# A change to a kernel

A Trainium2 kernel in Tile. Each change is traced through the code before it is run; then its result is given, and at the end why.

## The inputs

From the reference program:

~~~python
D_MODEL = 1024
BATCH = 1
SEQ = 256
DEPTH = 2
GRID_W = 64
CTX_LEN = 256
HEAD_DIM = 64
NA_HEADS = 8
NA_WIN_R = 8
NA_WIN_C = 16
NA_QBLK_C = 16
NA_KBAND_C = 32
FN_GROUPS = 8
FN_GROUP_DIM = 64
WA_HEADS = 8
WA_KV_HEADS = 2
WA_WINDOW = 128
WA_BLOCK = 128
D_FF = 2816
N_BRANCH = 3
N_MOD = 9
ROPE_BASE = 10000.0
EPS = 1e-6
NEG_INF = -1e30
NA_W = NA_HEADS * HEAD_DIM
FN_W = FN_GROUPS * FN_GROUP_DIM
WA_QW = WA_HEADS * HEAD_DIM
WA_KVW = WA_KV_HEADS * HEAD_DIM
BRANCH_W = NA_W
O_NA_K = NA_W
O_NA_V = 2 * NA_W
O_FN = 3 * NA_W
O_WA_Q = O_FN + FN_W
O_WA_K = O_WA_Q + WA_QW
O_WA_V = O_WA_K + WA_KVW
O_GATE = O_WA_V + WA_KVW
P_IN = O_GATE + N_BRANCH * D_MODEL
kernel_name = "hybrid_natten_fnet_swa_prefix_dit"
_drawn_inputs = setup_inputs
def setup_inputs(seed: int = 0) -> dict:
    key = jax.random.key(seed)
    ks = jax.random.split(key, 19)
    D = D_MODEL
    def nrm(k, shape, scale):
        return jax.random.normal(k, shape, jnp.float32) * scale
    return {
        "x": nrm(ks[0], (BATCH, SEQ, D), 1.0),
        "c": nrm(ks[1], (BATCH, D), 1.0),
        "ctx": nrm(ks[2], (BATCH, CTX_LEN, D), 1.0),
        "c_ctx": nrm(ks[3], (D,), 1.0),
        "w_ada": nrm(ks[4], (DEPTH, D, N_MOD * D), D ** -0.5),
        "b_ada": nrm(ks[5], (DEPTH, N_MOD * D), 0.02),
        "g_ffn1": 1.0 + nrm(ks[6], (DEPTH, D), 0.02),
        "ffn1_w13": nrm(ks[7], (DEPTH, D, 2 * D_FF), D ** -0.5),
        "ffn1_w2": nrm(ks[8], (DEPTH, D_FF, D), D_FF ** -0.5),
        "g_mix": 1.0 + nrm(ks[9], (DEPTH, D), 0.02),
        "w_in": nrm(ks[10], (DEPTH, D, P_IN), D ** -0.5),
        "na_bias": nrm(ks[11], (DEPTH, NA_HEADS, 2 * NA_WIN_R - 1, 2 * NA_WIN_C - 1), 0.1),
        "wa_sink": nrm(ks[12], (DEPTH, WA_HEADS), 1.0),
        "w_br": nrm(ks[13], (DEPTH, N_BRANCH, BRANCH_W, D), BRANCH_W ** -0.5),
        "w_out": nrm(ks[14], (DEPTH, D, D), D ** -0.5),
        "g_ffn2": 1.0 + nrm(ks[15], (DEPTH, D), 0.02),
        "ffn2_w13": nrm(ks[16], (DEPTH, D, 2 * D_FF), D ** -0.5),
        "ffn2_w2": nrm(ks[17], (DEPTH, D_FF, D), D_FF ** -0.5),
        "g_final": 1.0 + nrm(ks[18], (D,), 0.02),
    }
def setup_inputs(seed=0):
    import zlib
    import numpy as np
    out = dict(_drawn_inputs(seed))
    spreads = {}
    factors = {'g_ffn1': 4.955,
     'g_mix': 5.431,
     'na_bias': 8.0,
     'wa_sink': 8.0,
     'g_ffn2': 5.591,
     'g_final': 2.904}
    for name, (base, spread) in spreads.items():
        noise = np.random.default_rng([zlib.crc32(name.encode()), seed]).standard_normal(out[name].shape)
        drawn = base * np.exp(spread * noise) if base else spread * noise
        out[name] = jnp.asarray(drawn.astype(out[name].dtype))
    for name, factor in factors.items():
        out[name] = (out[name] * factor).astype(out[name].dtype)
    return out
~~~

## The kernel

This version passes the check below.

~~~python
from contextlib import ExitStack
import numpy as np
import concourse.bass as bass
from concourse import mybir
F32 = mybir.dt.float32
F32R = mybir.dt.float32r
AF = mybir.ActivationFunctionType
ALU = mybir.AluOpType
PSUM = bass.MemoryType.PSUM
D = 1024
KD = D // 128
DEPTH = 2
NLAT = 256
NCTX = 256
NT = NLAT + NCTX
DFF = 2816
KH = DFF // 2 // 128
HD = 64
GRID_W = 64
ROWS = NLAT // GRID_W
WIN_R = 8
WIN_C = 16
WINDOW = 128
O_NA_Q, O_NA_K, O_NA_V, O_FN, O_WA_Q, O_WA_K, O_WA_V, O_GATE = (
    0, 512, 1024, 1536, 2048, 2560, 2688, 2816)
EPS = 1e-6
NEG = -1e30
SUB = 8
N_SUB = 424
N_ACT = 60
TAIL = 3
FOLD = (1, 2, 3)
EARLY_GATES = 6, 12
DUES = [[0.76, 0.237, 2.231, 2.747, 2.824, 1.036, 0.573, 0.572, 1, 7.458],
        [0.8, 0.9, 1.044, 1.349, 1.9, 0.994, 0.21, 0.494, 2, 5.963]]
class Weights:
    def __init__(self, nc, src, raw_p, w_p):
        self.nc, self.src, self.raw_p, self.w_p = nc, src, raw_p, w_p
        self.order, self.pos = [], 0
        self.loaded = self.n_hi = self.n_lo = 0
        self.raw, self.hi, self.lo = {}, {}, {}
        self.on_tile = None
        self.lo_engine = nc.vector
        self.ahead = 1
    def load_to(self, n):
        while self.loaded < min(n, N_SUB):
            t = self.raw_p.tile([128, SUB * 128], F32, tag="raw", name="raw")
            self.nc.sync.dma_start(out=t, in_=self.src[self.loaded])
            self.raw[self.loaded] = t
            self.loaded += 1
    def hi_to(self, n):
        while self.n_hi < min(n, N_SUB):
            i = self.n_hi
            self.load_to(i + 1)
            wh = self.w_p.tile([128, SUB * 128], F32R, tag="w", name="wh")
            self.nc.scalar.activation(out=wh, in_=self.raw[i], func=AF.Copy)
            self.hi[i] = wh
            self.n_hi += 1
    def lo_to(self, n):
        while self.n_lo < min(n, N_SUB):
            i = self.n_lo
            self.hi_to(i + 1)
            wl = self.w_p.tile([128, SUB * 128], F32R, tag="w", name="wl")
            self.lo_engine.tensor_tensor(out=wl, in0=self.raw.pop(i), in1=self.hi[i].bitcast(F32), op=ALU.subtract)
            self.lo[i] = wl
            self.n_lo += 1
    def align(self, n):
        while self.pos % n:
            self.next(None)
    def next(self, key, width=1):
        n, o = divmod(self.pos, SUB)
        assert o + width <= SUB
        if o == 0:
            self.hi.pop(n - 1, None)
            self.lo.pop(n - 1, None)
            self.lo_to(n + 1)
            self.hi_to(n + 1 + self.ahead)
            self.load_to(self.n_lo + 5)
        elif o == SUB // 2:
            self.lo_to(n + 1 + self.ahead)
        if self.on_tile and o % self.tile_step == 2:
            self.on_tile()
        self.order.append((key, width))
        self.pos += width
        s = slice(o * 128, (o + width) * 128)
        return self.hi[n][:, s], self.lo[n][:, s]
class Background:
    def __init__(self, em):
        self.em = em
        self.steps, self.at = [], 0
        self.done = {(0, 0), (0, 1)}
        self.loads, self.tiles, self.n_loaded = [], {}, 0
        for l in range(DEPTH):
            for g in range(9):
                if (l, g) in self.done:
                    continue
                nv = 2 if (l == 0 or g < 5) else 1
                for j in range(KD):
                    self.loads.append((l, g, j))
                    for v in range(nv):
                        self.steps.append((self._sum, (l, g, j, v, len(self.loads) - 1)))
                self.steps.append((self._fin, (l, g, nv)))
    def load_to(self, n):
        em = self.em
        while self.n_loaded < min(n, len(self.loads)):
            t = em.raw_p.tile([128, D], F32, tag="ada", name="ada", bufs=2)
            em.nc.sync.dma_start(out=t, in_=em.d["w_ada"][self.loads[self.n_loaded]])
            self.tiles[self.n_loaded] = t
            self.n_loaded += 1
    def _sum(self, l, g, j, v, i):
        self.load_to(i + 1)
        self.em.ada_sum(self.tiles[i], l, g, j, v)
        if self.steps[self.at][0] != self._sum or self.steps[self.at][1][4] != i:
            self.tiles.pop(i)
            self.load_to(i + 3)
        return True
    def _fin(self, l, g, nv):
        self.em.ada_finish(l, g, slice(0, nv), slice(0, KD))
        self.done.add((l, g))
    def step(self, n):
        while n > 0 and self.at < len(self.steps):
            f, a = self.steps[self.at]
            self.at += 1
            if f(*a):
                n -= 1
    def need(self, l, g):
        while (l, g) not in self.done:
            self.step(1)
class Norm:
    def __init__(self, em, l, g, n, ready=None):
        self.em, self.l, self.g, self.n, self.ready = em, l, g, n, ready
        self.r, self.sums, self.u, self.hn = {}, {}, {}, {}
        self.work, self.at, self.late = {}, 0, lambda: None
        vs = range(n // 256)
        self.order = [(v, k) for v in vs for k in range(KD)]
    def stage1(self, *vs):
        em, nc = self.em, self.em.nc
        ps = em.ps()
        n = 2 * len(vs)
        for i in range(n):
            s = slice(vs[0] * 256 + i * 128, vs[0] * 256 + (i + 1) * 128)
            nc.tensor.matmul(ps[:, i:i + 1], lhsT=em.ssq[:, s], rhs=em.mean, start=True, stop=em.sq7 is None)
            if em.sq7 is not None:
                nc.tensor.matmul(ps[:, i:i + 1], lhsT=em.sq7[:, s], rhs=em.mean, start=False, stop=True)
        t, r = em.small(), em.small()
        nc.vector.tensor_scalar(out=t[:, :n], in0=ps[:, :n], scalar1=EPS, scalar2=None, op0=ALU.add)
        nc.vector.reciprocal(out=r[:, :n], in_=t[:, :n])
        s = em.small()
        nc.scalar.activation(out=s[:, :n], in_=r[:, :n], func=AF.Sqrt)
        for i, v in enumerate(vs):
            self.sums[v] = s[:, 2 * i:2 * i + 2]
    def stage2(self, *vs):
        em = self.em
        ps = em.ps()
        for i, v in enumerate(vs):
            for j in range(2):
                c = slice(i * 256 + j * 128, i * 256 + (j + 1) * 128)
                em.nc.tensor.matmul(ps[:, c], lhsT=self.sums[v][:, j:j + 1].to_broadcast([128, 128]),
                                    rhs=em.ident, start=True, stop=True)
            self.r[v] = ps[:, i * 256:(i + 1) * 256]
    def _step(self, t):
        em, nc = self.em, self.em.nc
        sh, sc = em.mod[self.l, 3 * self.g], em.mod[self.l, 3 * self.g + 1]
        if t < len(self.order):
            v, k = self.order[t]
            s = slice(v * 256, (v + 1) * 256)
            if v == 0:
                self.u[k] = (em.act(), em.act())
            hs = em.tmp()[:, :256]
            nc.vector.scalar_tensor_tensor(out=hs, in0=self.r[v], scalar=sc[:, v, k:k + 1], in1=em.h[k][:, s],
                                           op0=ALU.mult, op1=ALU.mult)
            nc.scalar.activation(out=self.u[k][0][:, s], in_=hs, func=AF.Identity, bias=sh[:, v, k:k + 1])
            self.work[t] = hs
        if 0 <= t - 1 < len(self.order):
            v, k = self.order[t - 1]
            s = slice(v * 256, (v + 1) * 256)
            hi, lo = self.u[k]
            nc.vector.scalar_tensor_tensor(out=lo[:, s], in0=self.work.pop(t - 1), scalar=sh[:, v, k:k + 1],
                                           in1=hi[:, s].bitcast(F32), op0=ALU.add, op1=ALU.subtract)
    def _first(self, k):
        em, nc = self.em, self.em.nc
        hn, u32 = em.tmp(), em.tmp()
        nc.gpsimd.tensor_tensor(out=hn, in0=em.h[k], in1=self.first_r, op=ALU.mult)
        sh, sc = em.mod[self.l, 3 * self.g], em.mod[self.l, 3 * self.g + 1]
        hi, lo = self.u[k] = em.act(), em.act()
        for out in (hi, u32):
            for v in range(2):
                s = slice(v * 256, (v + 1) * 256)
                nc.scalar.activation(out=out[:, s], in_=hn[:, s], func=AF.Identity,
                                     scale=sc[:, v, k:k + 1], bias=sh[:, v, k:k + 1])
        self.late = lambda: (nc.vector if k % 2 else nc.gpsimd).tensor_tensor(
            out=lo, in0=u32, in1=hi.bitcast(F32), op=ALU.subtract)
    def chunks(self, k):
        if self.ready:
            while self.at < min(k + 2, KD):
                late = self.late
                self._first(self.at)
                late()
                self.at += 1
                if self.at + 1 < KD:
                    self.ready(self.at + 1)
            if self.at == KD:
                self.late()
                self.late = lambda: None
            return
        while self.at < min(k + 2, len(self.order) + 1):
            if self.at < len(self.order):
                v, c = self.order[self.at]
                self.em.bg.need(self.l, 3 * self.g + 1)
                if v not in self.r:
                    self.stage1(v)
                    self.stage2(v)
            self._step(self.at)
            self.at += 1
    def all(self):
        return [self.u[k] for k in range(KD)]
class Emit:
    def __init__(self, ctx, tc, d):
        self.tc, self.nc, self.d = tc, tc.nc, d
        pool = lambda name, bufs, **k: ctx.enter_context(tc.tile_pool(name=name, bufs=bufs, **k))
        self.const = pool("const", 1)
        self.act_p = pool("act", N_ACT)
        self.raw_p = pool("raw", 5)
        self.w_p = pool("w", 8)
        self.mod_p = pool("mod", 2)
        self.sm_p = pool("sm", 4)
        self.ps_p = pool("ps", 8, space=PSUM)
        self.W = Weights(self.nc, d["ws"], self.raw_p, self.w_p)
        self.mod = {}
    def ps(self):
        return self.ps_p.tile([128, 512], F32, tag="ps", name="ps")
    def act(self):
        return self.act_p.tile([128, NT], F32R, tag="act", name="act")
    def tmp(self):
        return self.act_p.tile([128, NT], F32, tag="act", name="tmp")
    def small(self, n=4):
        return self.sm_p.tile([128, n], F32, tag="sm", name="sm", bufs=16)
    def mm3(self, ps, w, x, start, stop):
        mm = self.nc.tensor.matmul
        mm(ps, lhsT=w[0], rhs=x[0], start=start, stop=False)
        mm(ps, lhsT=w[0], rhs=x[1], start=False, stop=False)
        mm(ps, lhsT=w[1], rhs=x[0], start=False, stop=stop)
    def split(self, src, dst, scale=None):
        nc = self.nc
        hi, lo = dst
        if scale is None:
            nc.scalar.activation(out=hi, in_=src, func=AF.Copy)
            nc.vector.tensor_tensor(out=lo, in0=src, in1=hi.bitcast(F32), op=ALU.subtract)
        else:
            nc.scalar.activation(out=hi, in_=src, func=AF.Copy, scale=scale)
            nc.vector.scalar_tensor_tensor(out=lo, in0=src, scalar=scale, in1=hi.bitcast(F32),
                                           op0=ALU.mult, op1=ALU.subtract)
    def ada_sum(self, w, l, g, j, v, half=None):
        if (l, g) not in self.mod:
            self.mod[l, g] = self.mod_p.tile([128, 2, KD], F32, tag=f"mod{g}", name=f"mod{g}")
        m = self.mod[l, g][:, v, j:j + 1]
        ks = slice(0, D) if half is None else slice(half * 512, half * 512 + 512)
        self.nc.vector.tensor_tensor_reduce(out=self.dump[:, ks], in0=w, in1=self.silu_row[:, v, ks], scale=1.0,
                                            scalar=m if half else 0.0, op0=ALU.mult, op1=ALU.add, accum_out=m)
    def ada_finish(self, l, g, vs, js, src=None):
        nc = self.nc
        m = self.mod[l, g][:, vs, js]
        b = self.b_ada[:, l, g, js][:, None, :].to_broadcast(list(m.shape))
        nc.vector.tensor_tensor(out=m, in0=m if src is None else src, in1=b, op=ALU.add)
        if g in (1, 4, 7):
            gain = self.gains[:, l, g // 3, js][:, None, :].to_broadcast(list(m.shape))
            nc.vector.scalar_tensor_tensor(out=m, in0=m, scalar=1.0, in1=gain, op0=ALU.add, op1=ALU.mult)
        elif g in (2, 8):
            nc.vector.tensor_scalar(out=m, in0=m, scalar1=0.5, scalar2=None, op0=ALU.mult)
    def first_loads(self, half):
        self.first_w["scale", half] = [self.tmp() for _ in range(KD)]
        for i, t in enumerate(self.first_w["scale", half]):
            self.nc.sync.dma_start(out=t, in_=self.d["w_ada_sc"][half, i])
        yield
        for k in range(half * 4, half * 4 + 4):
            self.first_w[k] = [self.tmp() for _ in range(2)]
            for i, t in enumerate(self.first_w[k]):
                self.nc.sync.dma_start(out=t, in_=self.d["w_ada"][0, 0, k, :, i * 512:i * 512 + 512])
            if k % 2:
                self.W.load_to(min(3, k // 2 + 1))
    def first_scale(self, half):
        nc = self.nc
        ps, row, pt = self.ps(), self.tmp(), self.ps()
        for i, w in enumerate(self.first_w.pop(("scale", half))):
            nc.tensor.matmul(ps[:2, :], lhsT=self.silu_c[:, i, :], rhs=w, start=i == 0, stop=i == KD - 1)
            if i % 2:
                yield
        nc.scalar.activation(out=row[:2, :], in_=ps[:2, :], func=AF.Copy)
        for j in range(4):
            nc.tensor.matmul(pt[:, 2 * j:2 * j + 2], lhsT=row[:2, j * 128:j * 128 + 128], rhs=self.ident[:2, :2],
                             start=True, stop=True)
        if half == 0:
            self.mod[0, 1] = self.mod_p.tile([128, 2, KD], F32, tag="mod1", name="mod1")
        self.ada_finish(0, 1, slice(0, 2), slice(half * 4, half * 4 + 4),
                        pt[:, :8].rearrange("p (j v) -> p v j", v=2))
    def first_shift(self, k):
        for half, w in enumerate(self.first_w.pop(k)):
            for v in range(2):
                self.ada_sum(w, 0, 0, k, v, half)
        self.ada_finish(0, 0, slice(0, 2), slice(k, k + 1))
    def setup(self):
        nc, d = self.nc, self.d
        c = self.const
        cin = c.tile([128, KD, 2], F32, name="cin")
        nc.sync.dma_start(out=cin, in_=d["c"])
        self.silu_c = c.tile([128, KD, 2], F32, name="silu_c")
        nc.scalar.activation(out=self.silu_c, in_=cin, func=AF.Silu)
        self.ident = c.tile([128, 128], F32, name="ident")
        nc.sync.dma_start(out=self.ident, in_=d["ident"])
        rows = [self.tmp() for _ in range(4)]
        for i, t in enumerate(rows):
            nc.sync.dma_start(out=t[:1, :], in_=d["c_row"][i:i + 1])
        self.b_ada = c.tile([128, DEPTH, 9, KD], F32, name="b_ada")
        nc.sync.dma_start(out=self.b_ada, in_=d["b_ada"])
        self.gains = c.tile([128, DEPTH, 3, KD], F32, name="gains")
        nc.sync.dma_start(out=self.gains, in_=d["gains"])
        self.first_w = {}
        loads = self.first_loads(0), self.first_loads(1)
        next(loads[0])
        self.h = [c.tile([128, NT], F32, name=f"h{k}") for k in range(KD)]
        for k in range(KD):
            nc.sync.dma_start(out=self.h[k], in_=d["h"][k])
        for _ in loads[0]:
            pass
        for _ in loads[1]:
            pass
        self.silu_row = c.tile([128, 2, D], F32, name="silu_row")
        self.dump = c.tile([128, D], mybir.dt.bfloat16, name="dump")
        self.bg = Background(self)
        self.mean = c.tile([128, 1], F32, name="mean")
        nc.vector.memset(self.mean, 1.0 / D)
        ones = c.tile([1, 128], F32, name="ones")
        nc.vector.memset(ones, 1.0)
        self.W.lo_engine = nc.gpsimd
        for i, t in enumerate(rows):
            ps = self.ps()
            nc.tensor.matmul(ps, lhsT=ones, rhs=t[:1, :], start=True, stop=True)
            nc.scalar.activation(out=self.silu_row[:, i // 2, i % 2 * 512:i % 2 * 512 + 512], in_=ps, func=AF.Silu)
        scale = self.first_scale(0)
        for _ in range(KD // 2):
            next(scale)
        for k in range(KD):
            self.stat(k, 0, NT, True)
        norm = Norm(self, 0, 0, NT, self.first_shift)
        next(scale, None)
        norm.stage1(0, 1)
        self.first_shift(0)
        self.W.hi_to(1)
        self.W.lo_to(1)
        norm.stage2(0, 1)
        norm.first_r = self.tmp()
        nc.scalar.activation(out=norm.first_r[:, :256], in_=norm.r[0], func=AF.Copy)
        nc.scalar.activation(out=norm.first_r[:, 256:], in_=norm.r[1], func=AF.Copy)
        self.first_shift(1)
        self.g_fin = c.tile([128, KD], F32, name="g_fin")
        self.cos = c.tile([128, NLAT], F32, name="cos")
        self.sin = c.tile([128, NLAT], F32, name="sin")
        self.masks = c.tile([128, 11, NLAT], F32, name="masks")
        nc.gpsimd.memset(self.masks[:, 10, :], 0.0)
        self.sink = c.tile([128, DEPTH, 4, 4], F32, name="sink")
        self.nsink = c.tile([128, DEPTH, 4, 4], F32, name="nsink")
        return norm
    def setup_mix(self):
        nc, d = self.nc, self.d
        nc.sync.dma_start(out=self.g_fin, in_=d["g_final"])
        nc.sync.dma_start(out=self.cos, in_=d["cos"])
        nc.sync.dma_start(out=self.sin, in_=d["sin"])
        nc.sync.dma_start(out=self.masks[:, 8:10, :], in_=d["wa_mask"])
        nc.sync.dma_start(out=self.sink, in_=d["sink"].partition_broadcast(128))
        yield
        nc.gpsimd.tensor_scalar(out=self.nsink, in0=self.sink, scalar1=-1.0, scalar2=None, op0=ALU.mult)
    def mix_loads(self, l):
        self.raw_dft = [self.tmp() for _ in range(2)]
        self.nc.sync.dma_start(out=self.raw_dft[0], in_=self.d["dft_n"])
        self.nc.sync.dma_start(out=self.raw_dft[1][:, :256], in_=self.d["dft_d"])
        self.na_bias_load(l, 0)
        self.na_bias_load(l, 1)
    def stat(self, j, lo, hi, first=False):
        nc = self.nc
        h = self.h[j][:, lo:hi]
        if j == 0:
            self.ssq, self.sq7 = self.tmp(), None
            nc.gpsimd.tensor_tensor(out=self.ssq[:, lo:hi], in0=h, in1=h, op=ALU.mult)
        elif j < KD - 1 or first:
            sq = self.tmp()[:, :hi - lo]
            if first:
                nc.scalar.activation(out=sq, in_=h, func=AF.Square)
            else:
                nc.gpsimd.tensor_tensor(out=sq, in0=h, in1=h, op=ALU.mult)
            add = nc.vector if first else nc.gpsimd
            add.tensor_tensor(out=self.ssq[:, lo:hi], in0=self.ssq[:, lo:hi], in1=sq, op=ALU.add)
        else:
            if self.sq7 is None:
                self.sq7 = self.tmp()
            nc.scalar.activation(out=self.sq7[:, lo:hi], in_=h, func=AF.Square)
    def add_to_h(self, ps, l, g, j, v):
        h = self.h[j][:, v * 256:(v + 1) * 256]
        self.nc.vector.scalar_tensor_tensor(out=h, in0=ps, scalar=self.mod[l, g][:, v, j:j + 1], in1=h,
                                            op0=ALU.mult, op1=ALU.add)
    def project_out(self, tiles, x, l, gate, n, nxt):
        kx = len(x)
        def group(j, lo, hi):
            ps = self.ps()
            for k in range(kx):
                w = self.W.next(tiles(j, k))
                self.mm3(ps[:, :hi - lo], w, (x[k][0][:, lo:hi], x[k][1][:, lo:hi]), k == 0, k == kx - 1)
            for v in range(lo // 256, hi // 256):
                self.add_to_h(ps[:, v * 256 - lo:(v + 1) * 256 - lo], l, gate, j, v)
            if nxt is not None:
                self.stat(j, lo, hi)
        tail = TAIL if nxt is not None and n == NT else 0
        for j in range(KD - tail):
            group(j, 0, n)
        for j in range(KD - tail, KD):
            group(j, 0, NLAT)
        if nxt is None:
            return
        if not tail:
            nxt.stage1(0)
            nxt.stage2(0)
        for i in range(tail):
            group(KD - tail + i, NLAT, NT)
            if i == 0:
                nxt.stage1(0)
            elif i == 1:
                nxt.stage2(0)
                nxt.chunks(3)
    def ffn(self, l, which, n, norm, nxt):
        nc, W = self.nc, self.W
        gate = 2 if which == 1 else 8
        w13, w2 = f"ffn{which}_w13", f"ffn{which}_w2"
        def swish(pa, pb):
            s = self.tmp()
            nc.scalar.activation(out=s[:, :n], in_=pa[:, :n], func=AF.Silu)
            nc.vector.tensor_tensor(out=s[:, :n], in0=s[:, :n], in1=pb[:, :n], op=ALU.mult)
            gh, gl = self.act(), self.act()
            self.split(s[:, :n], (gh[:, :n], gl[:, :n]))
            return gh, gl
        def first(passes):
            pss = [self.ps() for _ in range(4)]
            W.lo_engine = nc.gpsimd if norm.ready else nc.vector
            for vs in passes:
                lo, hi = 256 * vs[0], 256 * (vs[-1] + 1)
                for k in range(KD):
                    norm.chunks(vs[0] * KD + k + (not norm.ready))
                    if norm.ready:
                        if k == 0:
                            scale = self.first_scale(1)
                        for _ in range(2):
                            next(scale, None)
                    if vs == (0,) and n == NT:
                        if k == 2:
                            norm.stage1(1)
                        elif k == 4:
                            norm.stage2(1)
                    x = tuple(t[:, lo:hi] for t in norm.u[k])
                    for q in range(4):
                        w = W.next((w13, l, k * 128, (q % 2) * DFF + (q // 2) * 128))
                        self.mm3(pss[q][:, lo:hi], w, x, k == 0, k == KD - 1)
            W.lo_engine = nc.vector
            W.ahead = 2
            return [swish(pss[0], pss[1]), swish(pss[2], pss[3])]
        for half in range(2):
            g = []
            if half == 0:
                g = first([(0, 1)] if norm.ready else [(0,), (1,)] if n == NT else [(0,)])
                u = norm.all()
                ux = [(a[:, :n], b[:, :n]) for a, b in u]
            self.W.on_tile = lambda: self.bg.step(1)
            self.W.tile_step = 4 if l == 0 else 8
            for i in range(half * KH + len(g), (half + 1) * KH):
                pss = self.ps(), self.ps()
                for ab in range(2):
                    for k in range(KD):
                        w = W.next((w13, l, k * 128, ab * DFF + i * 128))
                        self.mm3(pss[ab][:, :n], w, ux[k], k == 0, k == KD - 1)
                g.append(swish(*pss))
            if half == 0:
                self.bg.need(l, gate)
            if half and which == 1:
                if l == 0:
                    self.mix_setup = self.setup_mix()
                    next(self.mix_setup)
                self.mix_loads(l)
            if half:
                self.W.on_tile = None
            self.project_out(lambda j, k: (w2, l, (half * KH + k) * 128, j * 128), g, l, gate, n,
                             nxt if half else None)
    def project_rows(self, l, u, col, lo, hi, before=None):
        pss = [self.ps() for _ in range(lo, hi, 128)]
        self.W.align(4)
        mm = self.nc.tensor.matmul
        for k in range(KD):
            if before:
                before(k)
            w = self.W.next(("w_in", l, k * 128, col), 4)
            for t, ps in enumerate(pss):
                s = slice(lo + t * 128, lo + (t + 1) * 128)
                mm(ps, lhsT=u[k][0][:, s], rhs=w[0], start=k == 0, stop=False)
                mm(ps, lhsT=u[k][0][:, s], rhs=w[1], start=False, stop=False)
                mm(ps, lhsT=u[k][1][:, s], rhs=w[0], start=False, stop=k == KD - 1)
        return pss
    def split_heads(self, ps):
        out = []
        for a in range(2):
            t = self.act()
            t4 = t.rearrange("p (h s d) -> p h s d", s=2, d=HD)
            src = ps[:, a * 256:(a + 1) * 256].rearrange("p (h d) -> p h d", d=HD)
            self.split(src, (t4[:, :, 0, :], t4[:, :, 1, :]))
            out.append(t)
        return out
    def fourier(self, l, norm, n):
        nc, d = self.nc, self.d
        raw = self.raw_dft
        def lat(k):
            norm.chunks(k)
            if k == 2:
                norm.stage1(1)
            elif k == 4:
                norm.stage2(1)
        def pairs(pss):
            out = []
            for ps in pss:
                t = (self.act(), self.act())
                self.split(ps, t)
                out.append(t)
            return out
        def folded(pss):
            t, a, b = self.tmp(), self.tmp(), self.tmp()
            nc.scalar.activation(out=t, in_=pss[1], func=AF.Copy)
            nc.vector.tensor_tensor(out=a, in0=pss[0], in1=t, op=ALU.add)
            nc.vector.tensor_tensor(out=b, in0=pss[0], in1=t, op=ALU.subtract)
            return a, b
        x = self.project_rows(l, norm.u, O_FN, 0, NLAT, lat)
        norm.chunks(KD + 1)
        parts, x = x, []
        def ctx(k):
            norm.chunks(KD + k)
            if k == 5:
                x.append(folded(parts))
        if n > NLAT:
            parts = self.project_rows(l, norm.u, O_FN, NLAT, n, ctx)
        else:
            norm.chunks(2 * KD)
        yield
        x.append(folded(parts))
        self.W.lo_engine = nc.vector
        yield
        x = [pairs(t) for t in x]
        yield
        dft, = pairs(raw[:1])
        bd = (self.act(), self.act())
        self.split(raw[1][:, :256], (bd[0][:, :256], bd[1][:, :256]))
        yield
        ys, out = [], []
        def along_tokens(fc):
            fs = slice(fc * 128, (fc + 1) * 128)
            pss = []
            for s in range(n // 256):
                ps = self.ps()
                for i, t in enumerate(x[s]):
                    c = slice(i * 256, (i + 1) * 256)
                    self.mm3(ps[:, c], (t[0][:, fs], t[1][:, fs]), (dft[0][:, c], dft[1][:, c]), True, True)
                pss.append(ps)
            ys.append([])
            for ps in pss:
                t = (self.act(), self.act())
                v = "p (c e k) -> p e c k"
                self.split(ps.rearrange("p (e c k) -> p e c k", e=2, c=2),
                           [a.rearrange(v, e=2, c=2) for a in t])
                ys[-1].append(t)
        def along_channels(fc):
            ps = self.ps()
            for s, y in enumerate(ys[fc]):
                for i in range(2):
                    b, c = slice(i * 128, (i + 1) * 128), slice(i * 256, (i + 1) * 256)
                    self.mm3(ps[:, s * 256:(s + 1) * 256], (bd[0][:, b], bd[1][:, b]),
                             (y[0][:, c], y[1][:, c]), i == 0, i == 1)
            ys[fc] = None
            f = self.act()[:, :n], self.act()[:, :n]
            self.split(ps[:, :n].rearrange("p (s e k) -> p s e k", e=2, k=128),
                       [a.rearrange("p (s k e) -> p s e k", e=2, k=128) for a in f])
            out.append(f)
        for fc in range(4):
            along_tokens(fc)
            if fc >= 2:
                along_channels(fc - 2)
        along_channels(2)
        along_channels(3)
        yield out
    def na_bias_load(self, l, p):
        self.nc.sync.dma_start(out=self.masks[:, p % 2 * 4:p % 2 * 4 + 4, :], in_=self.d["na_bias"][l, p])
    def attention(self, makers, fill):
        nc = self.nc
        blocks = []
        def scores(b, i):
            nk, k0 = len(b["kc"]) * 128, b["kc"][0] * 128
            hp, qt = divmod(i, 2)
            qs = slice(b["q0"] + qt * 128, b["q0"] + qt * 128 + 128)
            ps = self.ps()
            q, k, k_lo = b["q"][hp], b["k"][hp], b["k"][2 + hp]
            nc.tensor.matmul(ps[:, :nk], lhsT=q[:, qs], rhs=k[:, k0:k0 + nk], start=True, stop=False)
            nc.tensor.matmul(ps[:, :nk], lhsT=q[:, qs], rhs=k_lo[:, k0:k0 + nk], start=False, stop=True)
            return ps[:, :nk]
        def weights(b, i, ps):
            nk = len(b["kc"]) * 128
            e, nm = self.tmp(), b["nm"][:, i:i + 1]
            m = b["mask"][i]
            two = lambda t: t.rearrange("p (a k) -> p a k", k=NLAT)
            blocks = (self.masks[:, m:m + 1, :] if nk == NLAT else self.masks[:, m:11:10 - m, :])
            nc.vector.tensor_tensor_reduce(out=two(e[:, :nk]), in0=two(ps), in1=blocks, scale=-1.0,
                                           scalar=b["init"][i], op0=ALU.add, op1=ALU.min, accum_out=nm)
            nc.scalar.activation(out=e[:, :nk], in_=e[:, :nk], func=AF.Exp, scale=-1.0, bias=nm,
                                 accum_out=b["sum"][:, i:i + 1])
            if b["sink"] is not None:
                nc.scalar.activation(out=b["es"][:, i:i + 1], in_=b["sink"][:, i:i + 1], func=AF.Exp, bias=nm)
            b["p"].append(e)
        def normalise(b, i0, i1):
            nk = len(b["kc"]) * 128
            r, s = b["r"][:, i0:i1], b["sum"][:, i0:i1]
            if b["sink"] is not None:
                nc.vector.tensor_tensor(out=s, in0=s, in1=b["es"][:, i0:i1], op=ALU.add)
                yield
            nc.vector.reciprocal(out=r, in_=s)
            yield
            for i in range(i0, i1):
                e = b["p"][i][:, :nk]
                nc.vector.tensor_scalar(out=e, in0=e, scalar1=b["r"][:, i:i + 1], scalar2=None, op0=ALU.mult)
        def transposes(b, c):
            ps = self.ps()
            for i in range(4):
                nc.tensor.transpose(ps[:, i * 128:(i + 1) * 128], b["p"][i][:, c * 128:(c + 1) * 128], self.ident)
            t = (self.act(), self.act())
            nc.scalar.activation(out=t[0], in_=ps, func=AF.Copy)
            b["pt"][c] = (t, ps)
        def small_part(b, c):
            t, ps = b["pt"][c]
            nc.vector.tensor_tensor(out=t[1], in0=ps, in1=t[0].bitcast(F32), op=ALU.subtract)
        def values(b, c):
            n = len(b["kc"])
            if c == 0:
                b["ps"] = self.ps(), self.ps()
            t, _ = b["pt"].pop(c)
            for hp in range(2):
                cs = slice(hp * 256, hp * 256 + 256)
                v = b["v"](b["kc"][c], hp)
                for j in range(2):
                    nc.tensor.matmul(b["ps"][hp][:, :256], lhsT=v, rhs=t[j][:, cs],
                                     start=c == 0 and j == 0, stop=c == n - 1 and j == 1)
            if c == n - 1:
                b["t"] = self.tmp()
                for hp in range(2):
                    for j in range(2):
                        nc.scalar.activation(out=b["t"][hp * 64:hp * 64 + 64, j * 256:j * 256 + 256],
                                             in_=b["ps"][hp][j * 64:j * 64 + 64, :256], func=AF.Copy)
        def gather(b):
            add = nc.vector if b is blocks[-1] else nc.gpsimd
            t = b.pop("t")
            add.tensor_tensor(out=b["o"][:, b["q0"]:b["q0"] + 256], in0=t[:, :256], in1=t[:, 256:], op=ALU.add)
            b["left"]()
        def at(g, first, n):
            i, c = divmod(g - first, 4)
            if 0 <= i < len(makers):
                if n is None:
                    n = len(blocks[i]["kc"])
                if c < n:
                    return blocks[i], c
            return None
        for g in range(4 * len(makers) + 8):
            if g % 4 == 0 and g // 4 < len(makers):
                b = makers[g // 4]()
                for name in ("nm", "sum", "es", "r"):
                    b[name] = self.small()
                b["p"], b["pt"] = [], {}
                blocks.append(b)
            x = at(g, 0, 4)
            ps = scores(*x) if x else None
            norms = []
            for i in range(2):
                y = at(g, 3 + 2 * i, 1)
                if y:
                    norms.append(normalise(y[0], 2 * i, 2 * i + 2))
            def more():
                for y in norms:
                    next(y, None)
            more()
            y = at(g, 7, None)
            if y:
                small_part(*y)
            more()
            y = at(g, 6, None)
            if y:
                transposes(*y)
            for i in range(max(0, g // 4 - 4), len(blocks)):
                b = blocks[i]
                if g == 4 * i + 8 + len(b["kc"]) - 1 and "t" in b:
                    gather(b)
            more()
            if x:
                weights(*x, ps)
                if g % 4 == 3 and x[0]["after"]:
                    x[0]["after"]()
            y = at(g, 7, None)
            if y:
                values(*y)
            fill((g + 1) / 4)
        for b in blocks:
            if "t" in b:
                gather(b)
    def mix(self, l, norm, nxt):
        nc, W = self.nc, self.W
        ctxq = l < DEPTH - 1
        n = NT if ctxq else NLAT
        per = n // 256
        fourier = self.fourier(l, norm, n)
        next(fourier)
        u = norm.all()
        if l == 0:
            next(self.mix_setup, None)
        v_na = [self.split_heads(ps) for ps in self.project_rows(
            l, u, O_NA_V, 0, NT, lambda k: next(fourier) if k in FOLD else None)]
        res, pending, later, items, spare, clock = {}, [], [], [], [], [0]
        def project(name, cols, n, evac):
            ps = self.ps()
            for k in range(KD):
                w = W.next(("w_in", l, k * 128, cols))
                self.mm3(ps[:, :n], w, (u[k][0][:, :n], u[k][1][:, :n]), k == 0, k == KD - 1)
                if k == KD - 1:
                    pending.append([evac(name, ps, n), 0])
                yield
        def stack(name, hi, lo, n):
            a, b = self.act(), self.act()
            x, y = slice(0, 64), slice(64, 128)
            if "q" in name[0]:
                moves = (a, x, hi, x), (a, y, lo, x), (b, x, lo, y), (b, y, hi, y)
                res[name] = a, b
            else:
                c, d = self.act(), self.act()
                moves = ((a, x, hi, x), (a, y, hi, x), (b, x, hi, y), (b, y, hi, y),
                         (c, x, lo, x), (c, y, lo, x), (d, x, lo, y), (d, y, lo, y))
                res[name] = a, b, c, d
            for t, i, s, j in moves:
                nc.sync.dma_start(out=t[i, :n].bitcast(F32), in_=s[j, :n].bitcast(F32))
        def plain(scale):
            def evac(name, ps, n):
                hi, lo = self.act(), self.act()
                nc.scalar.activation(out=hi[:, :n], in_=ps[:, :n], func=AF.Copy, scale=scale)
                yield
                nc.vector.scalar_tensor_tensor(out=lo[:, :n], in0=ps[:, :n], scalar=scale,
                                               in1=hi[:, :n].bitcast(F32), op0=ALU.mult, op1=ALU.subtract)
                stack(name, hi, lo, n)
            return evac
        def rope(scale):
            def evac(name, ps, n):
                t, r = self.tmp()[:, :n], self.tmp()[:, :NLAT]
                nc.scalar.activation(out=t, in_=ps[:, :n], func=AF.Copy)
                for b in range(4):
                    o = 32 * (b ^ 1)
                    nc.sync.dma_start(out=r[32 * b:32 * b + 32], in_=t[o:o + 32, :NLAT])
                yield 2
                for x, y, z, op in ((t, t, self.cos, ALU.mult), (r, r, self.sin, ALU.mult), (t, t, r, ALU.add)):
                    nc.gpsimd.tensor_tensor(out=x[:, :NLAT], in0=y[:, :NLAT], in1=z, op=op)
                yield 1
                hi, lo = self.act(), self.act()
                nc.scalar.activation(out=hi[:, :n], in_=t, func=AF.Copy, scale=scale)
                yield
                nc.vector.scalar_tensor_tensor(out=lo[:, :n], in0=t, scalar=scale, in1=hi[:, :n].bitcast(F32),
                                               op0=ALU.mult, op1=ALU.subtract)
                stack(name, hi, lo, n)
            return evac
        def raw(name, ps, n):
            if not spare:
                t = self.tmp()
                spare.extend(t[:, i:i + n] for i in range(0, NT, n))
            t = spare.pop()
            nc.scalar.activation(out=t, in_=ps[:, :n], func=AF.Copy)
            res[name] = t
            yield
        def turn(name, ps, n):
            t = self.tmp()
            nc.scalar.activation(out=t, in_=ps, func=AF.Copy)
            yield
            pt = self.ps()
            for i in range(4):
                nc.tensor.transpose(pt[:, i * 128:(i + 1) * 128], t[:, i * 128:(i + 1) * 128], self.ident)
            yield
            res[name] = self.split_heads(pt)
        def push(due, name, cols, n, evac):
            items.append((due, project(name, cols, n, evac)))
        P = DUES[l]
        for p in range(4):
            due = max(0.0, P[0] * p - P[1])
            push(due, ("nk", p), O_NA_K + 128 * p, NT, plain(1.0))
            push(due, ("nq", p), O_NA_Q + 128 * p, n, plain(0.125))
        push(P[2], "wv", O_WA_V, NT, turn)
        push(P[3], ("wk", 0), O_WA_K, NT, rope(1.0))
        for p in range(4):
            push(P[4] + P[5] * p, ("wq", p), (O_WA_Q + p * 64, O_WA_Q + (p + 4) * 64), n, rope(0.125))
            if p:
                push(P[4] + P[5] * p + P[6], ("gate", p - 1), O_GATE + (p - 1) * D, n, raw)
        n_early = EARLY_GATES[l]
        for i in range(3, n_early):
            push(P[9] + P[7] * (i - 3), ("gate", i), O_GATE + i % 3 * D + i // 3 * 128, n, raw)
        total, points = 0, [(0.0, 0)]
        for due, _ in items:
            total += KD
            if points[-1][0] == due:
                points[-1] = (due, total)
            else:
                points.append((due, total))
        done = [0]
        def pieces(n, force=False):
            for _ in range(n):
                for job in pending + later:
                    if job[1] <= clock[0] or force:
                        break
                else:
                    return
                wait = next(job[0], "end")
                if wait == "end":
                    (pending if job in pending else later).remove(job)
                else:
                    job[1] = clock[0] + (wait or 0)
        def fill(t, n=P[8]):
            k, t = total, t / per
            for (t0, s0), (t1, s1) in zip(points, points[1:]):
                if t <= t1:
                    k = round(s0 + (s1 - s0) * (t - t0) / (t1 - t0))
                    break
            if t <= 0:
                k = points[0][1]
            clock[0] += 1
            pieces(n)
            while done[0] < k:
                if next(items[0][1], 0) == 0:
                    items.pop(0)
                else:
                    done[0] += 1
        def ready(name):
            while name not in res:
                pieces(1, True)
            return res[name]
        o_na, o_wa = [], []
        def split_out(o, p):
            hi, lo = self.act()[:, :n], self.act()[:, :n]
            nc.scalar.activation(out=hi, in_=o[p][:, :n], func=AF.Copy)
            yield
            nc.vector.tensor_tensor(out=lo, in0=o[p][:, :n], in1=hi.bitcast(F32), op=ALU.subtract)
            o[p] = hi, lo
        def left(o, p, lat):
            if o is o_na and (not lat or not ctxq):
                return lambda: later.append([split_out(o, p), 0])
            return lambda: None
        def na_block(p, lat):
            def make():
                if lat:
                    o_na.append(self.tmp())
                return dict(q=ready(("nq", p)), k=ready(("nk", p)), q0=0 if lat else NLAT, o=o_na[p], sink=None,
                            kc=[0, 1, 2, 3] if lat else [2, 3], init=[3e38] * 4, left=left(o_na, p, lat),
                            after=(lambda: self.na_bias_load(l, p + 2)) if lat and p < 2 else None,
                            mask=[p % 2 * 4 + i if lat else 10 for i in range(4)],
                            v=lambda kc, hp: v_na[kc][p // 2][:, (p % 2 * 2 + hp) * 128:(p % 2 * 2 + hp + 1) * 128])
            return make
        def wa_block(p, lat):
            def make():
                if lat:
                    o_wa.append(self.tmp())
                v = ready("wv")
                return dict(q=ready(("wq", p)), k=ready(("wk", 0)), q0=0 if lat else NLAT, o=o_wa[p],
                            sink=self.sink[:, l, p, :], left=left(o_wa, p, lat), kc=[0, 1, 2, 3] if lat else [2, 3], after=None,
                            init=[self.nsink[:, l, p, i:i + 1] for i in range(4)],
                            mask=[8 + i % 2 if lat else 10 for i in range(4)],
                            v=lambda kc, hp: v[kc // 2][:, (kc % 2 * 2 + hp) * 128:(kc % 2 * 2 + hp + 1) * 128])
            return make
        makers = [mk(p, lat) for mk in (na_block, wa_block) for p in range(4) for lat in ([True, False] if ctxq else [True])]
        fill(0.0)
        pieces(4)
        f = next(fourier)
        W.lo_engine = nc.gpsimd
        self.attention(makers, fill)
        W.lo_engine = nc.vector
        while pending or later:
            pieces(1, True)
        early = [ready(("gate", i)) for i in range(n_early)]
        self.merge(l, u, (o_na, f, o_wa), early, n, nxt)
    def merge(self, l, u, branches, early, n, nxt):
        nc, W = self.nc, self.W
        s32, s = [], []
        def split_s(x):
            t = (self.act(), self.act())
            self.split(x[:, :n], (t[0][:, :n], t[1][:, :n]))
            return t[0][:, :n], t[1][:, :n]
        def gates(j):
            sg = []
            for b in range(3):
                if early:
                    t = x = early.pop(0)
                else:
                    t, x = self.tmp(), self.ps()
                    for k in range(KD):
                        w = W.next(("w_in", l, k * 128, O_GATE + b * D + j * 128))
                        self.mm3(x[:, :n], w, (u[k][0][:, :n], u[k][1][:, :n]), k == 0, k == KD - 1)
                nc.scalar.activation(out=t[:, :n], in_=x[:, :n], func=AF.Sigmoid)
                sg.append(t)
            return sg
        parts = branches[0], branches[1], [split_s(x) for x in branches[2]]
        sgs = gates(0)
        for j in range(KD):
            sg = sgs
            if j < KD - 1:
                sgs = gates(j + 1)
            if j == KD - 1:
                s = [split_s(x) for x in s32]
            for b in range(3):
                ps = self.ps()
                for k in range(4):
                    rows = (k * 64, (k + 4) * 64) if b == 2 else k * 128
                    w = W.next((("w_br", b), l, rows, j * 128))
                    self.mm3(ps[:, :n], w, parts[b][k], k == 0, k == 3)
                nc.vector.tensor_tensor(out=sg[b][:, :n], in0=sg[b][:, :n], in1=ps[:, :n], op=ALU.mult)
            t = self.tmp()
            add = nc.gpsimd.tensor_tensor if j < KD - 1 else nc.vector.tensor_tensor
            add(out=t[:, :n], in0=sg[0][:, :n], in1=sg[1][:, :n], op=ALU.add)
            add(out=t[:, :n], in0=t[:, :n], in1=sg[2][:, :n], op=ALU.add)
            s32.append(t)
        s.append(split_s(s32[-1]))
        self.bg.need(l, 5)
        self.project_out(lambda j, k: ("w_out", l, k * 128, j * 128), s, l, 5, n, nxt)
    def finish(self, norm, out):
        nc = self.nc
        for k in range(KD):
            t = self.tmp()
            nc.vector.scalar_tensor_tensor(out=t[:, :NLAT], in0=self.h[k][:, :NLAT], scalar=self.g_fin[:, k:k + 1],
                                           in1=norm.r[0], op0=ALU.mult, op1=ALU.mult)
            nc.sync.dma_start(out=out[k], in_=t[:, :NLAT])
def emit(tc, d, out):
    with ExitStack() as ctx:
        e = Emit(ctx, tc, d)
        ctx.enter_context(tc.manual_schedule())
        norm = e.setup()
        for l in range(DEPTH):
            n = NT if l < DEPTH - 1 else NLAT
            mixed, last, nxt = Norm(e, l, 1, NT), Norm(e, l, 2, n), Norm(e, l + 1, 0, n)
            e.ffn(l, 1, NT, norm, mixed)
            e.mix(l, mixed, last)
            e.ffn(l, 2, n, last, nxt)
            norm = nxt
        e.finish(norm, out)
        assert -(-e.W.pos // SUB) == N_SUB, e.W.pos / SUB
    return e.W.order
def constants():
    f = np.float32
    t = np.arange(NLAT)
    nf = HD // 4
    inv = (f(10000.0) ** (-np.arange(nf, dtype=f) / f(nf))).astype(f)
    ang = np.concatenate([(t // GRID_W).astype(f)[:, None] * inv, (t % GRID_W).astype(f)[:, None] * inv], -1)
    cos, sin = np.cos(ang).T, np.sin(ang).T
    band = np.where(np.abs(t[:, None] - t[None]) <= WINDOW, 0.0, NEG).astype(f).reshape(2, 128, NLAT)
    ang_n = 2 * np.pi * (np.outer(t, t) % NLAT) / NLAT
    ang_n = ang_n[:NLAT // 2]
    dft_n = np.concatenate([wave(ang_n[:, i::2]) for i in range(2) for wave in (np.cos, np.sin)], -1)
    e = np.arange(HD)
    ang_d = 2 * np.pi * (np.outer(e, e) % HD) / HD
    eye = np.eye(2)
    dft_d = np.concatenate([np.kron(eye, np.cos(ang_d)), -np.kron(eye, np.sin(ang_d))], -1) / 128.0
    return {
        "ident": np.eye(128, dtype=f),
        "cos": np.concatenate([cos] * 4, 0),
        "sin": np.concatenate([-sin, sin] * 2, 0),
        "wa_mask": band.transpose(1, 0, 2),
        "dft_n": dft_n,
        "dft_d": dft_d,
    }
def pack(inputs, order):
    w = {k: np.asarray(v) for k, v in inputs.items()}
    a = {k: np.ascontiguousarray(v, dtype=np.float32) for k, v in constants().items()}
    fm = lambda t: t.reshape(t.shape[:-1] + (t.shape[-1] // 128, 128))
    h = np.concatenate([w["x"][0], w["ctx"][0]], 0)
    a["h"] = h.T.reshape(KD, 128, NT)
    a["c"] = fm(np.stack([w["c"][0], w["c_ctx"]])).transpose(2, 1, 0)
    a["c_row"] = np.stack([w["c"][0], w["c_ctx"]]).reshape(4, 512)
    a["b_ada"] = w["b_ada"].reshape(DEPTH, 9, KD, 128).transpose(3, 0, 1, 2)
    a["gains"] = fm(np.stack([w["g_ffn1"], w["g_mix"], w["g_ffn2"]], 1)).transpose(3, 0, 1, 2)
    a["g_final"] = fm(w["g_final"]).T
    a["w_ada"] = w["w_ada"].reshape(DEPTH, D, 9, KD, 128).transpose(0, 2, 3, 4, 1)
    a["w_ada_sc"] = w["w_ada"][0, :, D:2 * D].reshape(KD, 128, 2, 512).transpose(2, 0, 1, 3)
    c, t = np.arange(GRID_W), np.arange(NLAT)
    start = np.clip(c - WIN_C // 2, 0, GRID_W - WIN_C)
    inside = (c[None] >= start[:, None]) & (c[None] < start[:, None] + WIN_C)
    row, col = t // GRID_W, t % GRID_W
    dr = row[None] - row[:, None] + WIN_R - 1
    dc = np.clip(col[None] - col[:, None], 1 - WIN_C, WIN_C - 1) + WIN_C - 1
    b = np.full((DEPTH, 8, NLAT, NLAT), NEG, np.float32)
    inside = np.tile(inside, (ROWS, ROWS))
    b[:, :, inside] = w["na_bias"][:, :, dr[inside], dc[inside]]
    a["na_bias"] = b.reshape(DEPTH, 4, 2, 2, 128, NLAT).transpose(0, 1, 4, 2, 3, 5).reshape(DEPTH, 4, 128, 4, NLAT)
    s = w["wa_sink"]
    a["sink"] = np.stack([s[:, :4], s[:, :4], s[:, 4:], s[:, 4:]], -1)
    ws = np.zeros((N_SUB, 128, SUB * 128), np.float32)
    pos = 0
    def idx(i, n):
        if isinstance(i, tuple):
            return np.concatenate([np.arange(j, j + 64) for j in i])
        return np.arange(i, i + n)
    for key, width in order:
        if key is None:
            pos += 1
            continue
        name, l, r, c = key
        src = w[name[0]][l, name[1]] if isinstance(name, tuple) else w[name][l]
        n, o = divmod(pos, SUB)
        if not isinstance(r, tuple):
            src = src[r:r + 128]
        else:
            src = src[idx(r, 128)]
        src = src[:, idx(c, 0)] if isinstance(c, tuple) else src[:, c:c + 128 * width]
        ws[n, :, o * 128:(o + width) * 128] = src
        pos += width
    a["ws"] = ws
    return {k: np.ascontiguousarray(v) for k, v in a.items()}
SHAPES = {
    "ws": (N_SUB, 128, SUB * 128), "w_ada": (DEPTH, 9, KD, 128, D), "w_ada_sc": (2, KD, 128, 512), "c_row": (4, 512), "h": (KD, 128, NT),
    "c": (128, KD, 2), "b_ada": (128, DEPTH, 9, KD), "gains": (128, DEPTH, 3, 8), "g_final": (128, 8),
    "na_bias": (DEPTH, 4, 128, 4, NLAT), "sink": (DEPTH, 4, 4), "ident": (128, 128),
    "cos": (128, NLAT), "sin": (128, NLAT), "wa_mask": (128, 2, NLAT),
    "dft_n": (128, 2 * NLAT), "dft_d": (128, 256),
}
def kernel(**inputs):
    import concourse.bacc as bacc
    import concourse.tile as tile
    from concourse.bass_utils import run_bass_kernel_spmd
    nc = bacc.Bacc("TRN2", target_bir_lowering=False, num_devices=1, dynamic_dma_scratch_size=1024)
    d = {k: nc.dram_tensor(f"in_{k}", s, F32, kind="ExternalInput").ap() for k, s in SHAPES.items()}
    out = nc.dram_tensor("out_y", (KD, 128, NLAT), F32, kind="ExternalOutput").ap()
    with tile.TileContext(nc) as tc:
        order = emit(tc, d, out)
    arrays = {f"in_{k}": v for k, v in pack(inputs, order).items()}
    r = run_bass_kernel_spmd(nc, [arrays], core_ids=[0])
    y = r.results[0]["out_y"]
    return np.ascontiguousarray(y.reshape(D, NLAT).T).reshape(1, NLAT, D)
~~~

## The check

Each version is built for the chip and then run in the instruction-level simulator with its race detector on. The run must end, and the outputs must be finite and agree with the reference within bounds. A version can fail by a data race, a semaphore race, a deadlock, NaN or inf, wrong values, a read of memory that it has not written, or a refusal by the build. The simulator fills memory that was never written with NaN and refuses most reads of bytes that still belong to an earlier tile. Tile gives a tile its slot at its first write; tiles of one tag take their slots in the order in which the code first writes them, while other ready work may be reordered; a deadlock over slots is found when the kernel is built. The race detector takes semaphore waits and drains, with what follows from them, as order. Queue order serves between TensorE's matmuls and transposes, except in the row-tile case below; on another engine it does not order a compute instruction's write after an earlier compute instruction's read, whatever the distance. It also counts as data races, when nothing orders them, two engines on one PSUM bank and 32-partition quadrant, reads included; two matmuls from different row tiles of one tiling mode into one bank and quadrant; and two Pool instructions in which different Q7 cores both read or both write the same 16 partitions, the cores being counted from each operand's start partition. A wait on an engine's compute instruction covers its earlier compute instructions. Most reads of SBUF or PSUM bytes last written under another tensor's name are refused, padding included.

## Change 1, to the kernel above

~~~diff
--- before.py
+++ after.py
@@ -61,7 +61,11 @@
             i = self.n_lo
             self.hi_to(i + 1)
             wl = self.w_p.tile([128, SUB * 128], F32R, tag="w", name="wl")
-            self.lo_engine.tensor_tensor(out=wl, in0=self.raw.pop(i), in1=self.hi[i].bitcast(F32), op=ALU.subtract)
+            raw, n = self.raw.pop(i), SUB * 128
+            step = n if self.lo_engine is self.nc.vector else n // 4
+            for o in range(0, n, step):
+                s = slice(o, o + step)
+                self.lo_engine.tensor_tensor(out=wl[:, s], in0=raw[:, s], in1=self.hi[i][:, s].bitcast(F32), op=ALU.subtract)
             self.lo[i] = wl
             self.n_lo += 1
     def align(self, n):
~~~

### Trace

1. One hunk, in `Weights.lo_to`. The single `tensor_tensor` that writes `wl` becomes a loop over column slices: one slice of 1024 when `lo_engine` is `nc.vector`, four of 256 otherwise. It touches `raw` (tag "raw", 5 bufs), `hi[i]` and `wl` (tag "w", 8 bufs), all SBUF `[128, 1024]`. No PSUM bank, tag, buffer count or explicit semaphore changes. New Python locals: `raw`, `n`, `step`, `o`, `s`.

2. Does `raw, n = self.raw.pop(i), SUB * 128` damage the loop? `n` is also the parameter in `while self.n_lo < min(n, N_SUB)`. After one trip `n` is 1024, and `min(1024, 424)` is 424. Any call that enters the body once therefore runs until `n_lo` is 424. The shadowing is real.

3. The first entry is in `setup`: `self.W.hi_to(1)`, then `self.W.lo_to(1)`, with `lo_engine = nc.gpsimd` set earlier. `first_loads` runs `load_to(min(3, k // 2 + 1))` for k = 1, 3, 5, 7, giving 1, 2, 3, 3, so raw 0 to 2 are loaded.
Trip i=0: `hi_to(1)` does nothing; `wl0` is written in slices 0:256, 256:512, 512:768, 768:1024; `n_lo` = 1.
Test: 1 < 424, where the old code tested 1 < 1 and returned.
Trip i=1: `hi_to(2)` writes `wh1`, then `wl1`.
Trip i=3: `load_to(4)` loads raw3, then `wh3`, `wl3`.
Trip i=423: raw423, `wh423`, `wl423`.
All 848 tiles of tag "w" are now first written inside `setup`.

4. Slots of tag "w": `self.w_p = pool("w", 8)`. The write order is wh0, wl0, wh1, wl1, wh2, wl2, wh3, wl3, which fills 8 slots. `wh4` needs a slot, so one of those eight must be released after all its readers. The readers of `wh0` include the matmuls on `self.hi[n][:, s]` handed out by `W.next`, first in `ffn`'s `first`, through `mm3(pss[q][:, lo:hi], w, x, ...)`. These are emitted after the whole loop of step 3.

5. What do those matmuls need? `x` is `norm.u[k]`, written in `_first` by `nc.scalar.activation(out=out[:, s], in_=hn[:, s], func=AF.Identity, ...)`, with `hn` from `nc.gpsimd.tensor_tensor(out=hn, in0=em.h[k], in1=self.first_r, ...)`. `first_r` comes from two ScalarE copies placed after `lo_to(1)` in `setup`. In code order all of these ScalarE instructions stand behind the `wh4` copy, and `hn` stands behind `wl4` on GpSimd. The Trainium skill, "PSUM — Partial Sum Buffer", states that the ScalarE, VectorE and GpSimd queues are strict FIFO. `emit` enters `tc.manual_schedule()`, whose body is not printed. If it keeps code order, the cycle is: `wh4` waits for a slot, the slot waits for the matmuls, the matmuls wait for `u[0]`, and `u[0]` sits behind `wh4` on ScalarE.

6. Could reordering of ready work break the cycle? Tag "act" work could move ahead of `wh4` where its own tag order allows. The coupling through "raw" is checked next: raw tiles are consumed in order by `wh`/`wl`, so raw4 onward wait only on "w" slots. Consumption of weights by `W.next` is also in order n = 0, 1, 2, so a fully free scheduler could in principle let the matmuls proceed and free slots one by one. The "ada" tag loads share the sync queue and are emitted after 421 raw loads, so they too would have to move ahead. The kernel's hand-paced prefetch (`ahead`, `load_to(self.n_lo + 5)`, `DUES`) under `manual_schedule` points to emission order being kept per engine; this leaves the cycle of step 5 standing in that case, and open only under free reordering.

7. Python state afterwards. `W.next` at o=0 pops `hi[n-1]` and `lo[n-1]`; `lo_to`, `hi_to` and `load_to` are now empty since all counters are 424. `self.hi[n]` and `self.lo[n]` exist for every n, so no lookup fails. `pos` is unchanged, so the assertion on `N_SUB` holds. Allocation stays at 8 and 5 bufs: no space refusal.

8. The slices themselves. `n // 4` = 256; 4 × 256 covers 1024 columns exactly. Every operand starts at partition 0, spans 128 partitions and lies in SBUF, legal for GpSimd. The Trainium skill, "GPSIMD Engine Reference", gives core k partitions 16k to 16k+15, so the four writes use the same core per partition group and disjoint columns. `raw` is written by its DMA and `hi[i]` by the ScalarE copy before the reads, under the same names. The values equal the old ones.

9. Weighing: the slicing is harmless; the overwritten `n` makes the first `lo_to(1)` emit all 424 hi/lo pairs against 8 slots before any consumer or its inputs are emitted. With per-engine code order, `wh4` can never get a slot. A slot deadlock found at build is expected first; a pass would need the scheduler to hoist nearly the whole kernel past these writes.

Verdict before the run: it deadlocks (chance of passing: 7 in 100).

### Result

The version deadlocked.

~~~text
DeadlockException: Deadlock detected!
Tile wh_291 (needed by I-292, InstActivation from kernel.py::56) is waiting for a slot of tag 'w' of pool 'w' (bufs=8); all of that tag's slots are held by wh_259, wh_266, wh_273, wh_282, wl_261, wl_268, wl_275, wl_284.
Tile raw_334 (needed by I-335, InstDMACopy from kernel.py::48) is waiting for a slot of tag 'raw' (without tag= or offset=, a tile's tag is its name) of pool 'raw' (bufs=5); all of that tag's slots are held by raw_289, raw_298, raw_307, raw_316, raw_325.
If the tiles on a line above must be live at the same time, raise bufs= for their tag or give some of them another tag.
  line 1039, in kernel: with tile.TileContext(nc) as tc:
~~~

## Trying a fix

Steps 2 to 5 found this fault: the assignment to `n` in `lo_to` turns its bound into 1024. The message fits: `wh_291` waits for a slot of tag 'w', whose 8 bufs are all held by `wh` and `wl` tiles, and `raw_334` waits behind the 5 held raw tiles. Only the local name has to change.

~~~diff
--- before.py
+++ after.py
@@ -62,7 +62,7 @@
             self.hi_to(i + 1)
             wl = self.w_p.tile([128, SUB * 128], F32R, tag="w", name="wl")
-            raw, n = self.raw.pop(i), SUB * 128
-            step = n if self.lo_engine is self.nc.vector else n // 4
-            for o in range(0, n, step):
+            raw, cols = self.raw.pop(i), SUB * 128
+            step = cols if self.lo_engine is self.nc.vector else cols // 4
+            for o in range(0, cols, step):
                 s = slice(o, o + step)
                 self.lo_engine.tensor_tensor(out=wl[:, s], in0=raw[:, s], in1=self.hi[i][:, s].bitcast(F32), op=ALU.subtract)
~~~

With `cols` as the local name, `while self.n_lo < min(n, N_SUB)` tests the caller's bound again, so the tiles are paced as in the passing kernel. The four slices of 256 columns cover all 1024, read and write under the same tile names and keep the partitions of each Q7 core. The new risk is small: more GpSimd instructions per tile, whose releases and waits must cover all four writes. No space total changes. Chance of passing: 95 in 100.

The patched version passed the check.

The pass confirms that restoring the caller's bound in `lo_to` cures the deadlock. It adds no order beyond what the slices need and gives up nothing of the change: the four 256-column GpSimd slices and the single VectorE slice stay. The one hunk was run on its own. The pass does not show which unprinted rule of `tc.manual_schedule()` closed the cycle, and the patched version was not run on a chip.

## Why change 1 failed

The deciding rule comes from Python and the code: `while self.n_lo < min(n, N_SUB)` reads its parameter again on every trip, so `n` has to keep the caller's value. It did so before the change, and `lo_to(1)` in `setup` returned after one pair, ahead of the matmuls that free slots of tag "w". That these matmuls were held behind the waiting ScalarE copy is likely rather than shown, since the message does not name them.

On a chip. The build stops while the instructions are being ordered, so no program exists and nothing reaches a chip.

The trace in hindsight. Step 2 found the overwritten `n`; steps 3 and 4 gave the kind and count of the holders and the waiting fifth `wh` that the message lists.

Step 1 is false in listing `n` under "New Python locals": it is the parameter of `lo_to`, as step 2 states. Step 6 is false in "raw4 onward wait only on "w" slots": raw9, `raw_334`, waits for a "raw" slot.

Steps 5, 6 and 9 rested on the unprinted `tc.manual_schedule()` and left open whether it keeps code order. The result settles that no reordering broke the cycle. The patched version keeps the four 256-column slices, which supports step 8 in the simulator. The trace named no second fault, and none showed once the name was changed.

To carry over. When an edit adds locals inside a loop that emits tiles, compare each name with the function's parameters and the loop condition. Then, at each first write of a tile, count the earlier tiles of its tag whose last use comes later in the code. If they fill `bufs`, check that those uses need neither this write nor anything that must wait behind it.
